# Tensor-engine schedule: slots of the side jobs in the input-projection phase, and the structure of the expert job loop

A Trainium2 kernel in raw Bass, reviewed for correctness before it was run.

## The reference

~~~python
import math
import jax, jax.numpy as jnp
from jax import lax
import numpy as np
D_MODEL = 2048
BATCH = 1
SEQ = 256
DEPTH = 1
CHUNK = 64
MIX_WIDTH = D_MODEL
CONV_CH = MIX_WIDTH // 2
SSM_CH = MIX_WIDTH - CONV_CH
CONV_WIDTH = 31
SSM_GROUP_WIDTH = 16
SSM_GROUPS = SSM_CH // SSM_GROUP_WIDTH
SSM_STATE = 64
IN_COLS = 2 * CONV_CH + 2 * SSM_CH
N_GROUPS = 4
EXPERTS_PER_GROUP = 8
TOP_K = 2
D_EXPERT = 512
EPS = 1e-6
kernel_name = 'hymba_conformer_s5_hmoe_trunk'
def rms_norm(x, g):
    xf = x.astype(jnp.float32)
    y = xf * lax.rsqrt(jnp.mean(xf * xf, axis=-1, keepdims=True) + EPS)
    return (y * g.astype(jnp.float32)).astype(x.dtype)
def layer_norm(x, g, b):
    xf = x.astype(jnp.float32)
    mu = jnp.mean(xf, axis=-1, keepdims=True)
    var = jnp.mean(jnp.square(xf - mu), axis=-1, keepdims=True)
    y = (xf - mu) * lax.rsqrt(var + EPS)
    return (y * g.astype(jnp.float32) + b.astype(jnp.float32)).astype(x.dtype)
def modulate(h, shift, scale):
    return h * (1.0 + scale[:, None, :]) + shift[:, None, :]
def conformer_conv(val, gate, dw_w, dw_b, ln_g, ln_b):
    z = val * jax.nn.sigmoid(gate)
    z = lax.conv_general_dilated(
        z, dw_w[:, None, :].astype(z.dtype), window_strides=(1,),
        padding=[(CONV_WIDTH - 1, 0)],
        dimension_numbers=('NWC', 'WIO', 'NWC'),
        feature_group_count=CONV_CH) + dw_b
    z = layer_norm(z, ln_g, ln_b)
    return jax.nn.silu(z)
def s5_ssm(u, gate, a_re, a_im, b_re, b_im, c_re, c_im, d_skip, log_dt):
    dtype = u.dtype
    bsz, seq, _ = u.shape
    f32 = jnp.float32
    uf = u.astype(f32).reshape(bsz, seq, SSM_GROUPS, SSM_GROUP_WIDTH)
    dt = jnp.exp(log_dt.astype(f32))[:, None]
    lr, li = a_re.astype(f32), a_im.astype(f32)
    mag = jnp.exp(lr * dt)
    ang = li * dt
    abar_re, abar_im = mag * jnp.cos(ang), mag * jnp.sin(ang)
    den = lr * lr + li * li
    nr, ni = abar_re - 1.0, abar_im
    f_re = (nr * lr + ni * li) / den
    f_im = (ni * lr - nr * li) / den
    br, bi = b_re.astype(f32), b_im.astype(f32)
    bb_re = f_re[..., None] * br - f_im[..., None] * bi
    bb_im = f_re[..., None] * bi + f_im[..., None] * br
    bu_re = jnp.einsum('blgh,gph->blgp', uf, bb_re)
    bu_im = jnp.einsum('blgh,gph->blgp', uf, bb_im)
    a_seq_re = jnp.broadcast_to(abar_re, (1, seq, SSM_GROUPS, SSM_STATE))
    a_seq_im = jnp.broadcast_to(abar_im, (1, seq, SSM_GROUPS, SSM_STATE))
    def combine(e1, e2):
        a1r, a1i, b1r, b1i = e1
        a2r, a2i, b2r, b2i = e2
        ar = a1r * a2r - a1i * a2i
        ai = a1r * a2i + a1i * a2r
        brr = a2r * b1r - a2i * b1i + b2r
        bii = a2r * b1i + a2i * b1r + b2i
        return (ar, ai, brr, bii)
    _, _, s_re, s_im = lax.associative_scan(combine, (a_seq_re, a_seq_im, bu_re, bu_im), axis=1)
    y = (jnp.einsum('blgp,ghp->blgh', s_re, c_re.astype(f32))
         - jnp.einsum('blgp,ghp->blgh', s_im, c_im.astype(f32)))
    y = y + uf * d_skip.astype(f32).reshape(SSM_GROUPS, SSM_GROUP_WIDTH)
    y = y.reshape(bsz, seq, SSM_CH)
    return (jax.nn.gelu(y) * jax.nn.sigmoid(gate.astype(f32))).astype(dtype)
def hier_moe(h, rg_w, rg_b, re_w, re_b, w_gate, w_up, w_down):
    bsz, seq, d = h.shape
    f32 = jnp.float32
    t = h.reshape(bsz * seq, d)
    g_logits = (t @ rg_w + rg_b).astype(f32)
    g_prob = jax.nn.softmax(g_logits, axis=-1)
    g_idx = jnp.argmax(g_logits, axis=-1)
    g_w = jnp.take_along_axis(g_prob, g_idx[:, None], axis=-1)
    e_logits = (jnp.einsum('td,gde->tge', t, re_w) + re_b).astype(f32)
    e_sel = jnp.take_along_axis(e_logits, g_idx[:, None, None], axis=1)[:, 0]
    top_v, top_i = lax.top_k(e_sel, TOP_K)
    top_w = jax.nn.softmax(top_v, axis=-1) * g_w
    e_w = jnp.sum(jax.nn.one_hot(top_i, EXPERTS_PER_GROUP, dtype=f32) * top_w[..., None], axis=1)
    comb = (jax.nn.one_hot(g_idx, N_GROUPS, dtype=f32)[:, :, None] * e_w[:, None, :]).astype(t.dtype)
    y = jnp.zeros_like(t)
    for g in range(N_GROUPS):
        a = jnp.einsum('td,edf->tef', t, w_gate[g])
        u = jnp.einsum('td,edf->tef', t, w_up[g])
        hm = jax.nn.silu(a) * u * comb[:, g, :, None]
        y = y + jnp.einsum('tef,efd->td', hm, w_down[g])
    return y.reshape(bsz, seq, d)
def setup_inputs(seed: int = 0) -> dict:
    key = jax.random.key(seed)
    ks = jax.random.split(key, 32)
    f32 = jnp.float32
    L, D = DEPTH, D_MODEL
    nrm = lambda k, shape, s: jax.random.normal(k, shape, f32) * s
    gain = lambda k, shape: 1.0 + 0.02 * jax.random.normal(k, shape, f32)
    n_idx = jnp.arange(SSM_STATE, dtype=f32)
    a_re = -0.5 + 0.01 * jax.random.normal(ks[10], (L, SSM_GROUPS, SSM_STATE), f32)
    a_im = math.pi * n_idx + 0.01 * jax.random.normal(ks[11], (L, SSM_GROUPS, SSM_STATE), f32)
    log_dt = jax.random.uniform(ks[18], (L, SSM_GROUPS), f32, math.log(1e-3), math.log(1e-1))
    return {
        'x': jax.random.normal(ks[0], (BATCH, SEQ, D), f32),
        'c': jax.random.normal(ks[1], (BATCH, D), f32),
        'w_ada': nrm(ks[2], (L, D, 6 * D), 0.5 * D ** -0.5),
        'b_ada': nrm(ks[3], (L, 6 * D), 0.02),
        'norm1_g': gain(ks[4], (L, D)),
        'w_in': nrm(ks[5], (L, D, IN_COLS), D ** -0.5),
        'conv_w': nrm(ks[6], (L, CONV_WIDTH, CONV_CH), CONV_WIDTH ** -0.5),
        'conv_b': nrm(ks[7], (L, CONV_CH), 0.02),
        'conv_ln_g': gain(ks[8], (L, CONV_CH)),
        'conv_ln_b': nrm(ks[9], (L, CONV_CH), 0.02),
        'ssm_a_re': a_re,
        'ssm_a_im': a_im,
        'ssm_b_re': nrm(ks[12], (L, SSM_GROUPS, SSM_STATE, SSM_GROUP_WIDTH), (2 * SSM_GROUP_WIDTH) ** -0.5),
        'ssm_b_im': nrm(ks[13], (L, SSM_GROUPS, SSM_STATE, SSM_GROUP_WIDTH), (2 * SSM_GROUP_WIDTH) ** -0.5),
        'ssm_c_re': nrm(ks[14], (L, SSM_GROUPS, SSM_GROUP_WIDTH, SSM_STATE), (2 * SSM_STATE) ** -0.5),
        'ssm_c_im': nrm(ks[15], (L, SSM_GROUPS, SSM_GROUP_WIDTH, SSM_STATE), (2 * SSM_STATE) ** -0.5),
        'ssm_d': nrm(ks[16], (L, SSM_CH), 1.0),
        'ssm_log_dt': log_dt,
        'out_norm_conv_g': gain(ks[17], (L, CONV_CH)),
        'out_norm_ssm_g': gain(ks[19], (L, SSM_CH)),
        'w_out': nrm(ks[20], (L, MIX_WIDTH, D), MIX_WIDTH ** -0.5),
        'norm2_g': gain(ks[21], (L, D)),
        'router_group_w': nrm(ks[22], (L, D, N_GROUPS), D ** -0.5),
        'router_group_b': nrm(ks[23], (L, N_GROUPS), 0.01),
        'router_expert_w': nrm(ks[24], (L, N_GROUPS, D, EXPERTS_PER_GROUP), D ** -0.5),
        'router_expert_b': nrm(ks[25], (L, N_GROUPS, EXPERTS_PER_GROUP), 0.01),
        'exp_w_gate': nrm(ks[26], (L, N_GROUPS, EXPERTS_PER_GROUP, D, D_EXPERT), D ** -0.5),
        'exp_w_up': nrm(ks[27], (L, N_GROUPS, EXPERTS_PER_GROUP, D, D_EXPERT), D ** -0.5),
        'exp_w_down': nrm(ks[28], (L, N_GROUPS, EXPERTS_PER_GROUP, D_EXPERT, D), D_EXPERT ** -0.5),
        'final_norm_g': gain(ks[29], (D,)),
    }
def reference(x, c, w_ada, b_ada, norm1_g, w_in, conv_w, conv_b, conv_ln_g, conv_ln_b,
              ssm_a_re, ssm_a_im, ssm_b_re, ssm_b_im, ssm_c_re, ssm_c_im, ssm_d, ssm_log_dt,
              out_norm_conv_g, out_norm_ssm_g, w_out, norm2_g,
              router_group_w, router_group_b, router_expert_w, router_expert_b,
              exp_w_gate, exp_w_up, exp_w_down, final_norm_g):
    c_act = jax.nn.silu(c)
    for l in range(DEPTH):
        mod = c_act @ w_ada[l] + b_ada[l]
        shift1, scale1, gate1, shift2, scale2, gate2 = jnp.split(mod, 6, axis=-1)
        h = modulate(rms_norm(x, norm1_g[l]), shift1, scale1)
        p = h @ w_in[l]
        o = 0
        conv_val = p[..., o:o + CONV_CH]; o += CONV_CH
        conv_gate = p[..., o:o + CONV_CH]; o += CONV_CH
        ssm_in = p[..., o:o + SSM_CH]; o += SSM_CH
        ssm_gate = p[..., o:o + SSM_CH]
        y_conv = conformer_conv(conv_val, conv_gate, conv_w[l], conv_b[l], conv_ln_g[l], conv_ln_b[l])
        y_ssm = s5_ssm(ssm_in, ssm_gate, ssm_a_re[l], ssm_a_im[l], ssm_b_re[l], ssm_b_im[l],
                       ssm_c_re[l], ssm_c_im[l], ssm_d[l], ssm_log_dt[l])
        y = jnp.concatenate([rms_norm(y_conv, out_norm_conv_g[l]),
                             rms_norm(y_ssm, out_norm_ssm_g[l])], axis=-1) @ w_out[l]
        x = x + gate1[:, None, :] * y
        h = modulate(rms_norm(x, norm2_g[l]), shift2, scale2)
        y = hier_moe(h, router_group_w[l], router_group_b[l], router_expert_w[l], router_expert_b[l],
                     exp_w_gate[l], exp_w_up[l], exp_w_down[l])
        x = x + gate2[:, None, :] * y
    return rms_norm(x, final_norm_g)
_drawn_inputs = setup_inputs
def setup_inputs(seed=0):
    import zlib
    import numpy as np
    out = dict(_drawn_inputs(seed))
    spreads = {}
    factors = {'norm1_g': 4.998,
     'conv_b': 4.071,
     'conv_ln_g': 5.516,
     'conv_ln_b': 8.0,
     'ssm_a_re': 64.0,
     'ssm_a_im': 3.22,
     'ssm_b_re': 16.407,
     'ssm_b_im': 24.891,
     'ssm_c_re': 4.102,
     'ssm_c_im': 3.747,
     'ssm_log_dt': 3.367,
     'out_norm_conv_g': 6.849,
     'out_norm_ssm_g': 5.464,
     'norm2_g': 3.822,
     'router_group_b': 7.467,
     'router_expert_b': 6.633,
     'final_norm_g': 8.095}
    for name, (base, spread) in spreads.items():
        noise = np.random.default_rng([zlib.crc32(name.encode()), seed]).standard_normal(out[name].shape)
        drawn = base * np.exp(spread * noise) if base else spread * noise
        out[name] = __import__('jax').numpy.asarray(drawn.astype(out[name].dtype))
    for name, factor in factors.items():
        out[name] = (out[name] * factor).astype(out[name].dtype)
    return out
~~~

## The kernel before

This version passed the check below.

Parts that the change does not touch are left out, as marked.

~~~python
import math
from contextlib import ExitStack
import concourse.bass as bass
from concourse import mybir
ALU = mybir.AluOpType
ACT = mybir.ActivationFunctionType
AX = mybir.AxisListType
F32 = mybir.dt.float32
I32 = mybir.dt.int32
U32 = mybir.dt.uint32
P = 128
D = 2048
T = 256
TT = T // P
KD = D // P
CH = 1024
CT_ = CH // P
TAPS = 31
PAD = TAPS - 1
G, HG, S = 64, 16, 64
PAIRS = G // 2
QUADS = PAIRS // 4
HALF = T // 2
NG, NE, F = 4, 8, 512
EXP = NG * NE
SLOTS = 64
HALF_SLOTS = SLOTS // TT
BE = 4
NB = EXP // BE
JOBS = (T // SLOTS) * NB
N = 512
EPS = 1e-6
MAGIC = 1.5 * 2.0 ** 23
TWO_PI_DOWN = 6.283185
PI_DOWN = 3.1415925
C1 = 6.28125
C2 = 0.0019350051879882812
C3 = 2 * math.pi - C1 - C2
RING = 12
UNIT = 2048
A_UNITS, B_UNITS, C_UNITS, D_UNITS = 36, 76, 32, 48
D_BASE = A_UNITS + B_UNITS + C_UNITS
assert D_BASE % RING == 0 and D_UNITS % RING == 0
A_LIST = [("scale", 0, i) for i in range(4)] + [("shift", 0, i) for i in range(4)]
for _b in range(3):
    A_LIST += [("scale", _b + 1, 0), ("scale", _b + 1, 1), ("u", _b, 0), ("scale", _b + 1, 2), ("scale", _b + 1, 3)]
    A_LIST += [("shift", _b + 1, i) for i in range(4)]
A_LIST += [("u", 3, 0)]
assert len(A_LIST) == A_UNITS
U_BANKS = [2, 3]
CHUNKS = [(1536, "gate", 4), (512, "value", 0), (1024, "gate", 0), (0, "value", 0), (2560, "u", 4),
          (3072, "out_gate", 0), (3584, "out_gate", 4)]
VALUE_1, VALUE_0, U_1 = 1, 3, 4
ADA_PARTS = [2, 3, 4, 5]
STEPS_B = 28
def ada_in_step(g):
    if g < 12:
        return 0
    return 1 if g < 16 else 3 if g < 20 else 4
ADA_FIRST = [sum(ada_in_step(x) for x in range(g)) for g in range(STEPS_B + 1)]
PART_END = [next(g for g in range(STEPS_B) if ADA_FIRST[g + 1] >= KD * (n + 1)) for n in range(3)]
DRIVE_AT = [1, 4, 11, 19, 60, 65, 70, 78]
READ_AT = [10, 17, 23, 29, 68, 73, 81, 86]
SUM_AT = [63, 74, 82]
def side_jobs(slot):
    return [("read", q) for q in range(QUADS) if READ_AT[q] == slot] + \
        [("drive", q) for q in range(QUADS) if DRIVE_AT[q] == slot] + \
        [("sum", n) for n in range(3) if SUM_AT[n] == slot]
def reads_before(slot):
    return sum(x < slot for x in READ_AT)
def sums_before(slot):
    return sum(x < slot for x in SUM_AT)
def stored_before(chunk, b):
    return 2 + 2 * (chunk - 1) + b + 1 if chunk else 0
JOB_LOADS = [(stage, pr, u2, x) for pr in range(2) for stage in range(2) for u2 in range(2) for x in range(2)] + \
    [(2, pr, u2, x) for pr in range(2) for u2 in range(2) for x in range(2)]
RING_PAIRS = RING // 2
assert len(JOB_LOADS) == D_UNITS // 2 and len(JOB_LOADS) % RING_PAIRS == 0
STEPS = [(pr, stage, u) for pr in range(2) for stage in range(2) for u in range(4)]
def trunk(nc, a, out):
    ctx = ExitStack()
    with ctx:
        def sb(name, shape, dt=F32):
            return ctx.enter_context(nc.sbuf_tensor(name, shape, dt))
        def sem(name):
            return ctx.enter_context(nc.semaphore(name))
        ring = sb("ring", [P, RING, UNIT])
        KB = 256
        arena = sb("arena", [P, 122 * KB])
        def at(kb, words, parts=P):
            o = int(kb * KB)
            return arena[0:parts, o:o + words]
        hT = at(0, 16 * KB).rearrange("p (k t) -> p k t", k=KD)
        cosT = at(16, 16 * KB).rearrange("p (q t) -> p q t", q=PAIRS)
        sinT = at(32, 16 * KB).rearrange("p (q t) -> p q t", q=PAIRS)
        uT = at(48, 8 * KB).rearrange("p (c t) -> p c t", c=CT_)
        zT = at(56, CT_ * (PAD + T)).rearrange("p (c t) -> p c t", c=CT_)
        rot = at(66, 32 * KB).rearrange("p (b w r t) -> p b w r t", b=2, w=2, r=4)
        driveT = at(98, 8 * KB).rearrange("p (c q s) -> p c q s", c=2, q=QUADS)
        readT = at(106, 8 * KB).rearrange("p (c q s) -> p c q s", c=2, q=QUADS)
        vals = at(114, 4 * KB).rearrange("p (c t) -> p c t", c=4)
        sgT = at(32, 8 * KB).rearrange("p (c t) -> p c t", c=CT_)
        xr = at(66, 16 * KB).rearrange("p (t d) -> p t d", t=TT)
        bst = at(82, 16 * KB, 32).rearrange("p (c s) -> p c s", c=2)
        cst = at(48, 4 * KB).rearrange("p (n s) -> p n s", n=16)
        cexp = at(70, 8 * KB).rearrange("p (n g s) -> p n g s", n=16, g=2)
        cwst = at(98, 4 * KB, TAPS + 1)
        vst = at(63, P, 88)
        prm = at(52, 18 * P, 32).rearrange("p (n s) -> p n s", n=18)
        btmp = at(102, 4 * KB).rearrange("p (n f) -> p n f", n=2)
        bdiag = at(114, 8 * KB).rearrange("p (c r g h) -> p c r g h", c=2, r=PAIRS, g=2)
        conv = at(16, 8 * KB).rearrange("p (c t) -> p c t", c=CT_)
        sq = at(56, 8 * KB).rearrange("p (c t) -> p c t", c=CT_)
        stat = at(114, 2 * T).rearrange("p (n t) -> p n t", n=2)
        mean_w = at(116, P)
        csum = at(117, T)
        x1sq = at(24, N)
        x1T = at(0, 16 * KB).rearrange("p (k t) -> p k t", k=KD)
        x1 = at(66, 16 * KB).rearrange("p (t d) -> p t d", t=TT)
        gate1 = at(82, 8 * KB)
        gtmp = at(90, 4 * KB).rearrange("p (b n) -> p b n", b=2)
        xT = at(16, 16 * KB).rearrange("p (k t) -> p k t", k=KD)
        x1p = at(32, 16 * KB).rearrange("p (t k q) -> p t k q", t=TT, k=KD)
        acc = x1
        yexp = [at(kb, 8 * KB).rearrange("p (n c) -> p n c", n=4) for kb in (48, 4)]
        silu = at(56, 2 * KB)
        hid = at(58, 2 * KB)
        hidT = [at(kb, 2 * KB).rearrange("p (j s) -> p j s", j=4) for kb in (60, 12)]
        onehot = at(63, KB)
        pick = at(62, KB)
        wpick = at(64, KB)
        junk = at(2, 2 * KB)
        wpickT = at(90, KB).rearrange("p (r q) -> p r q", r=2)
        EXTRA = [at(kb, 2 * UNIT) for kb in (98, 0)]
        gate2 = at(98, 8 * KB)
        fgain = at(106, 8 * KB)
        ident = sb("ident", [P, P])
        iota = sb("iota", [P, SLOTS])
        ccol = sb("ccol", [P, KD])
        modc = at(64.5, 3 * KD)
        g1, shift_bias, scale_bias = (modc[:, i * KD:(i + 1) * KD] for i in range(3))
        g2 = sb("g2", [P, KD])
        mod = sb("mod", [P, 6, KD])
        bada = sb("bada", [P, 4, KD])
        own = sb("own", [P, 32])
        modrow = sb("modrow", [P, N])
        ss = sb("ss", [P, 8])
        rstd = sb("rstd", [P, 4])
        decay = sb("decay", [P, PAIRS])
# ... lines 150 to 206 left out
        ps = ctx.enter_context(nc.psum_tensor("ps", [P, 8, N], F32))
        ab_dram = nc.dram_tensor("scale_shift_scratch", [2, D], F32, kind="Internal").ap()
        gate_dram = nc.dram_tensor("gate_scratch", [2, D], F32, kind="Internal").ap()
# ... lines 210 to 266 left out
        side_done = sem("side_bank_done")
        side_stored = sem("side_bank_stored")
        pads_ready = sem("conv_pads_ready")
        drive_done = sem("drive_done")
# ... lines 271 to 351 left out
        B_LIST = []
# ... lines 353 to 357 left out
        C_ORDER = [(n, q) for n in range(3) for q in (0, 1)] + [(n, q) for n in range(3) for q in (2, 3)] \
            + [(3, q) for q in range(4)]
        C_LIST = []
# ... lines 361 to 365 left out
        C_BASE = A_UNITS + B_UNITS
        OUT_AT = [C_BASE + C_LIST.index(("out", m)) for m in range(16)]
        GATE2_AT = [C_BASE + C_LIST.index(("gate2", i)) for i in range(KD)]
        CONSUMED = C_BASE + 16
        def consumed_by(n):
            return n + 1 - sum(x < n for x in GATE2_AT)
        OUT_BANKS = [(0, 1), (4, 5), (2, 3), (0, 1)]
        LAST_LOADS = (22, 23)
        SUM_BANKS, LAST_SUM_BANKS = (6, 4), (6, 0)
        HELD = len(EXTRA)
# ... lines 376 to 392 left out
        def _(sp):
# ... lines 394 to 477 left out
            HIDDEN, DOWN = range(0, 16), range(16, 24)
            job_loads(0, 0, HIDDEN, True)
            with sp.Fori(0, NB - 1) as j:
                job_loads(j, j * BE, DOWN)
                job_loads(j + 1, j * BE + BE, HIDDEN)
            sp.wait_ge(jobs_ready, 1)
            j_last = sp.value_load(job_last[0:1, 0:1], min_val=NB - 1, max_val=JOBS - 1)
            with sp.If(j_last > NB - 1):
                with sp.Fori(NB - 1, j_last) as j:
                    e0 = sp.value_load(jobi[0:1, bass.ds(j, 1)], min_val=0, max_val=EXP - BE)
                    job_loads(j, e0, DOWN)
                    e1 = sp.value_load(jobi[0:1, bass.ds(j + 1, 1)], min_val=0, max_val=EXP - BE)
                    job_loads(j + 1, e1, HIDDEN)
            e_last = sp.value_load(jobi[0:1, bass.ds(j_last, 1)], min_val=0, max_val=EXP - BE)
            job_loads(j_last, e_last, DOWN[:-2])
            last_units(j_last, e_last)
            for n in range(2 * TT):
                t, h = divmod(n, 2)
# ... lines 496 to 500 left out
        def _(pe):
# ... lines 502 to 607 left out
                else:
                    column_unit(n, kind, b, i)
            pe.wait_ge(c_silu, 1)
            a_unit(0)
            a_unit(1)
            a_unit(2)
            pe.wait_ge(consts_ready, 1)
            for g in range(4):
                turn_x(g)
            a_unit(3)
            for g in range(4, 8):
                turn_x(g)
            a_unit(4)
            turn_small()
            a_unit(5)
            columns(0)
            turn_router(0)
            a_unit(6)
            turn_router(1)
            a_unit(7)
            turn_b()
            columns(1)
            for n in range(8, 13):
                a_unit(n)
            turn_blocks(0)
            turn_blocks(1)
            columns(2)
            a_unit(13)
            a_unit(14)
            turn_blocks(2)
            turn_blocks(3)
            a_unit(15)
            a_unit(16)
            turn_blocks(4)
            columns(3)
            turn_blocks(5)
            for n in range(17, 20):
                a_unit(n)
            turn_blocks(6)
            for n in range(20, 22):
                a_unit(n)
            turn_blocks(7)
            columns(4)
            for n in range(22, 26):
                a_unit(n)
            columns(5)
            for n in range(26, 31):
                a_unit(n)
            columns(6)
            for n in range(31, 35):
                a_unit(n)
            columns(7)
            a_unit(35)
            def ada_unit(n, i, k):
                if k == 0:
                    if i:
                        pe.wait_ge(ada_copied, 8 + i)
                    else:
                        pe.wait_ge(chunk_stored, 1)
                s = arrived(n)
                for j in range(4):
                    last = mm(ps[32 * j:32 * j + 32, 2, :], ccol[:, k:k + 1].to_broadcast([P, 32]), ring[:, s, j * N:(j + 1) * N],
                              start=(k == 0), stop=(k == KD - 1), skip_group_check=True)
                last.then_inc(consumed, 1)
                if k == KD - 1:
                    pe.drain().then_inc(ada_done, 1)
            def chunk_unit(n, it, u, middle):
                s = arrived(n)
                for kk in range(4):
                    if kk == 2:
                        middle()
                    k = 4 * u + kk
                    for j in range(4):
                        if it and k == 0 and j % 2 == 0:
                            pe.wait_ge(chunk_stored, stored_before(it, j // 2))
                        last = mm(ps[:, j // 2, (j % 2) * T:(j % 2 + 1) * T],
                                  ring[:, s, kk * N + j * P:kk * N + (j + 1) * P], hT[:, k, :],
                                  start=(k == 0 and j % 2 == 0), stop=(k == KD - 1), skip_group_check=True)
                last.then_inc(consumed, 1)
                if u == 3:
                    pe.drain().then_inc(chunk_done, 1)
            def channel_sum(n):
                pe.wait_ge(sum_consts, 1)
                pe.wait_ge(reduced, n + 1)
                if n < 3:
                    pe.wait_ge(side_stored, reads_before(SUM_AT[n]))
                    if n:
                        pe.wait_ge(sum_kept, n)
                else:
                    pe.wait_ge(drive_read, QUADS)
                mm(ps[:, 3 if n < 3 else 7, 0:T], mean_w, csum, start=True, stop=True).then_inc(sums, 1)
            def side(slot):
                for job, q in side_jobs(slot):
                    if job == "drive":
                        pe.wait_ge(chunk_stored, q // 2 + 1 if q < 4 else 2 + 2 * U_1 + q // 2 - 1)
                        if q:
                            pe.wait_ge(drive_read, q)
                        else:
                            pe.wait_ge(bc_stored, 12)
                            pe.wait_ge(col_kept, 8)
                        for c in range(2):
                            for r in range(4):
                                rr = slice(32 * r, 32 * r + 32)
                                last = mm(ps[:, 4 + r, c * T:(c + 1) * T], driveT[rr, c, q, :], uT[rr, q, :],
                                          start=True, stop=True)
                        last.then_inc(drive_done, 1)
                    elif job == "read":
                        if q:
                            pe.wait_ge(side_stored, q)
                        else:
                            pe.wait_ge(chunk_stored, 2)
                        if sums_before(slot):
                            pe.wait_ge(sum_kept, sums_before(slot))
                        pe.wait_ge(states_ready, q + 1)
                        pe.wait_ge(skip_ready, q + 1)
                        b = q % 2
                        mm(ps[:, 3, 0:T], skip[:, :], uT[:, q, :], start=True, stop=False, skip_group_check=True)
                        for c, w, x in ((0, 0, 0), (0, 1, 1), (1, 0, 1), (1, 1, 0)):
                            for r in range(4):
                                last = mm(ps[32 * r:32 * r + 32, 3, 0:T], readT[:, c, q, 32 * r:32 * r + 32],
                                          rot[:, b, w, r, x * T:(x + 1) * T], start=False,
                                          stop=(c == 1 and w == 1), skip_group_check=True)
                        last.then_inc(side_done, 1)
                    else:
                        channel_sum(q)
            for m, (g, kind, i, k) in enumerate(B_LIST):
                n = A_UNITS + m
                if kind == "in":
                    side(3 * g)
                    chunk_unit(n, i, k, lambda: side(3 * g + 1))
                    side(3 * g + 2)
                else:
                    ada_unit(n, i, k)
            def out_units(ms):
                for m in ms:
                    c, q = C_ORDER[m]
                    s = arrived(OUT_AT[m])
                    src, k0 = (uT, 4 * q - 8) if q >= 2 else (conv, 4 * q)
                    if m == 0:
                        pe.wait_ge(chunk_stored, 16)
                        pe.wait_ge(ada_copied, 11)
                        pe.wait_ge(yc_ready, CT_)
                    if m == 2:
                        pe.wait_ge(drive_read, QUADS)
                    if m == 4:
                        pe.wait_ge(side_stored, QUADS)
                        pe.wait_ge(sum_kept, 3)
                    if m == 6:
                        pe.wait_ge(ys_ready, CT_)
                    for kk in range(4):
                        for t in range(TT):
                            if m == 12 and kk == 0:
                                pe.wait_ge(x1_ready, t + 1)
                            first = q == 0 and kk == 0
                            end = q == 3 and kk == 3
                            last = mm(ps[:, OUT_BANKS[c][t], :], src[:, k0 + kk, t * P:(t + 1) * P],
                                      ring[:, s, kk * N:(kk + 1) * N], start=first, stop=end, skip_group_check=True)
                    last.then_inc(consumed, 1)
                    if q == 3:
                        pe.drain().then_inc(out_done, 1)
            def turn_x1(n):
                for t in range(TT):
                    pe.wait_ge(x1_ready, 2 * n + t + 1)
                    for h in range(2):
                        if n:
                            pe.wait_ge(x1_kept, 2 * n + h - 1)
                        else:
                            pe.wait_ge(ab_kept, 1)
                        for i in range(2):
                            k = 4 * n + 2 * h + i
                            last = tr(ps[:, 6 + h, i * T + t * P:i * T + (t + 1) * P], x1[:, t, k * P:(k + 1) * P], P)
# ... lines 779 to 867 left out
                        unit = job_unit(i, x, first)
                        k = 4 * u + kk
                        slot = (2 * pr + x) * SLOTS
                        last = mm(ps[64 * x:64 * x + 64, stage, :], xT[:, k, slot:slot + SLOTS],
                                  unit[:, kk * N:(kk + 1) * N], start=(k == 0),
                                  stop=(k == KD - 1), skip_group_check=True)
                        if kk == 3:
                            last.then_inc(consumed, 1)
                if u == 3:
                    pe.drain().then_inc((gate_done, up_done)[stage], 1)
            def turn_hidden(j, pr):
                pe.wait_ge(hidden_ready, j * 2 + pr + 1)
                for i in range(4):
                    o = i // 2 * 2 * P + i % 2
                    last = tr(ps[:, 2 - 2 * pr, i * P:(i + 1) * P], hid[:, o:o + 2 * P - 1:2], P)
                last.then_inc(hidden_turned, 1)
            def turn_picks(j):
                pe.wait_ge(wpicks_ready, j + 1)
                for pr in range(2):
                    last = tr(ps[:, 6, pr * P:(pr + 1) * P], wpick[:, pr * P:(pr + 1) * P], P)
                last.then_inc(picks_turned, 1)
            def down(j, pr, u, last_job=False):
                if u == 0:
                    pe.wait_ge(hidden_stored, j * 2 + pr + 1)
                m = 16 + 4 * pr + u
                weights(j, m)
                if last_job and pr == 1 and u == 3:
                    last_halves()
                for n in range(4):
                    if u == 0 and pr == 1:
                        pe.wait_ge(down_stored, j * 8 + n + 1)
                    for t in range(TT):
                        for x in range(2):
                            src, dst = 64 * x + 32 * t, 64 * t + 32 * x
                            last = mm(ps[dst:dst + 32, 2 + n, :], hidT[pr][:, u, src:src + 32],
                                      job_unit(m, x, False)[:, n * N:(n + 1) * N], start=(u == 0), stop=(u == 3),
                                      skip_group_check=True)
                            if n == 3 and t == 1:
                                last.then_inc(consumed, 1)
                    if u == 3:
                        pe.drain().then_inc(down_done, 1)
            def combine(j, n, banks):
                if n == 0:
                    pe.wait_ge(scatter_ready, j + 1)
                if n >= 2:
                    pe.wait_ge(added, j * 8 + 2 * n - 2)
                for pr in range(2):
                    for t in range(TT):
                        rows = slice(64 * t, 64 * t + 64)
                        last = mm(ps[:, banks[n % 2] + t, :], wpickT[rows, pr, :], yexp[pr][rows, n, :], start=(pr == 0),
                                  stop=(pr == 1), skip_group_check=True)
                        if pr == 1:
                            last.then_inc(combined, 1)
            def job(j):
                for i in range(8):
                    down(j, i // 4, i % 4)
                    if i == 0:
                        turn_hidden(j, 1)
                        pe.wait_ge(scatter_ready, j + 1)
                    gather(j + 1, i)
                for i in range(16):
                    gate_up(j + 1, i)
                    if i == 0:
                        pe.wait_ge(down_stored, j * 8 + 8)
                        pe.wait_ge(tok_even, j * 8 + 16)
                        pe.wait_ge(tok_odd, j * 8 + 16)
                    if i < 8 and i % 2 == 0:
                        combine(j, i // 2, SUM_BANKS)
                    if i == 8:
                        turn_hidden(j + 1, 0)
                    if i == 9:
                        pe.wait_ge(added, j * 8 + 8)
                        turn_picks(j + 1)
            pe.wait_ge(x1_permuted, 8)
            gather(0, 0)
            gather(0, 1)
            for i in range(16):
                if i < 3:
                    gather(0, 2 * i + 2)
                    gather(0, 2 * i + 3)
                gate_up(0, i, True)
                if i == 8:
                    turn_hidden(0, 0)
                if i == 9:
                    turn_picks(0)
            with pe.Fori(0, NB - 1) as j:
                job(j)
            pe.wait_ge(jobs_ready, 1)
            j_last = pe.value_load(job_last[0:1, 0:1], min_val=NB - 1, max_val=JOBS - 1)
            with pe.If(j_last > NB - 1):
                with pe.Fori(NB - 1, j_last) as j:
                    job(j)
            for i in range(8):
                down(j_last, i // 4, i % 4, True)
                if i == 0:
                    turn_hidden(j_last, 1)
            for n in range(4):
                pe.wait_ge(down_stored, j_last * 8 + 4 + n + 1)
                combine(j_last, n, LAST_SUM_BANKS)
        @block.scalar
        def _(act):
            A = nc.scalar.activation
            for dst, src in (
                (ldt[:, :], a["ssm_log_dt"][0].rearrange("(r g) -> r g", g=2)),
                (prm[:, 0, :], a["ssm_a_re"][0].rearrange("(r g) s -> r (g s)", g=2)),
                (prm[:, 1, :], a["ssm_a_im"][0].rearrange("(r g) s -> r (g s)", g=2)),
            ):
                act.dma_start(dst, src).then_inc(ssm_landed, 16)
            act.wait_ge(c_landed, 16)
            A(ccol[:, :], ccol[:, :], ACT.Silu).then_inc(c_silu, 1)
            for dst, src in (
                (cwst[0:16, :], a["conv_w"][0, 0:16, :]),
                (cwst[16:TAPS, :], a["conv_w"][0, 16:TAPS, :]),
                (cwst[TAPS:TAPS + 1, :], a["conv_b"]),
            ):
                act.dma_start(dst, src).then_inc(setup_landed, 16)
            act.wait_ge(ssm_landed, 16 * 3)
            A(dt[:, :], ldt[:, :], ACT.Exp).then_inc(dt_ready, 1)
            for dst, src in (
                (vst[0:8, :], a["conv_ln_g"][0].rearrange("(c p) -> c p", p=P)),
                (vst[8:16, :], a["conv_ln_b"][0].rearrange("(c p) -> c p", p=P)),
                (vst[16:24, :], a["out_norm_conv_g"][0].rearrange("(c p) -> c p", p=P)),
                (vst[24:32, :], a["out_norm_ssm_g"][0].rearrange("(c p) -> c p", p=P)),
                (vst[32:40, :], a["ssm_d"][0].rearrange("(c p) -> c p", p=P)),
                (vst[40:56, :], a["norm1_g"][0].rearrange("(k p) -> k p", p=P)),
                (vst[56:88, :], a["b_ada"][0, 0:2 * D].rearrange("(k p) -> k p", p=P)),
            ):
                act.dma_start(dst, src).then_inc(setup_landed, 16)
            act.wait_ge(decay_in, 1)
            A(prm[:, 6, :], prm[:, 2, :], ACT.Exp).then_inc(decay_ready, 1)
            act.wait_ge(angle_in, 1)
            A(prm[:, 7, :], prm[:, 5, :], ACT.Sin).then_inc(angle_ready, 1)
            A(prm[:, 9, :], prm[:, 5, :], ACT.Abs).then_inc(angle_ready, 1)
            act.wait_ge(angle_ready, 2)
            A(prm[:, 8, :], prm[:, 9, :], ACT.Sin, scale=-1.0, bias=halfpi[0:32, :]).then_inc(angle_ready, 1)
            for dst, src in (
                (wst[:, 0:P * NG], a["router_group_w"][0].rearrange("(k p) g -> k (p g)", k=KD)),
                (wst[:, P * NG:P * (NG + NE)], a["router_expert_w"][0, 0].rearrange("(k p) e -> k (p e)", k=KD)),
                (wst[:, P * (NG + NE):P * (NG + 2 * NE)], a["router_expert_w"][0, 1].rearrange("(k p) e -> k (p e)", k=KD)),
                (wst[:, P * (NG + 2 * NE):P * (NG + 3 * NE)], a["router_expert_w"][0, 2].rearrange("(k p) e -> k (p e)", k=KD)),
                (wst[:, P * (NG + 3 * NE):P * (NG + 4 * NE)], a["router_expert_w"][0, 3].rearrange("(k p) e -> k (p e)", k=KD)),
            ):
                act.dma_start(dst, src).then_inc(wr_landed, 16)
            for t in range(TT):
                act.wait_ge(x_landed[t], 16)
                A(at(8 * t, UNIT), xr[:, t, :], ACT.Square, accum_out=ss[:, t:t + 1]).then_inc(x_squares, 1)
            act.wait_ge(x_var, 1)
            A(rstd[:, 2:4], rstd[:, 0:2], ACT.Sqrt).then_inc(x_root, 1)
            for dst, src in (
                (bst[:, 0, :], a["ssm_b_re"][0].rearrange("(r g) s h -> r (g s h)", g=2)),
                (bst[:, 1, :], a["ssm_b_im"][0].rearrange("(r g) s h -> r (g s h)", g=2)),
            ):
                act.dma_start(dst, src).then_inc(b_landed, 16)
            for dst, src in (
                (cst[:, 0:8, :], a["ssm_c_re"][0].rearrange("g (hh h) s -> (g hh) h s", hh=2)),
                (cst[:, 8:16, :], a["ssm_c_im"][0].rearrange("g (hh h) s -> (g hh) h s", hh=2)),
            ):
                act.dma_start(dst, src).then_inc(cm_landed, 16)
            def keep_x(g):
                act.wait_ge(x_turned, g + 1)
                nc.scalar.copy(hT[:, 2 * g:2 * g + 2, :].rearrange("p k t -> p (k t)"), ps[:, g % 4, :]).then_inc(x_even, 1)
            def column_copy(x):
                act.wait_ge(ada_done, x + 1)
                if x:
                    act.wait_ge(col_done, x)
                nc.scalar.copy(modrow[:, :], ps[:, 6 + x % 2, :]).then_inc(ada_copied, 1)
            def keep_drive(r):
                act.wait_ge(bc_turned, r + 1)
                c, q = r // 2, (r % 2) * 4
                nc.scalar.copy(driveT[:, c, q:q + 4, :].rearrange("p q s -> p (q s)"), ps[:, 4 + r % 2, :]).then_inc(bc_stored, 1)
            def keep_read(r):
                act.wait_ge(bc_turned, r + 1)
                act.wait_ge(blocks_zero, 2)
                c, o = (r - 4) // 2, (r % 2) * 4
                for g in range(2):
                    rows = slice(64 * g, 64 * g + 64)
                    dst = readT[rows, c, :, :].rearrange("p q s -> p (q s)").rearrange("p (n g a h) -> p g n a h", g=2, a=2, h=8)
# ... lines 1045 to 1107 left out
            def side(slot):
                for job, q in side_jobs(slot):
                    if job == "read":
                        act.wait_ge(side_done, q + 1)
                        A(uT[:, q, :], ps[:, 3, 0:T], ACT.Gelu_apprx_tanh).then_inc(side_stored, 1)
                    if job == "sum":
                        act.wait_ge(sums, q + 1)
                        if q == 0:
# ... lines 1116 to 1197 left out
            def store_hidden(j, pr):
                act.wait_ge(hidden_turned, j * 2 + pr + 1)
                nc.scalar.copy(hidT[pr].rearrange("p j s -> p (j s)"), ps[:, 2 - 2 * pr, :]).then_inc(hidden_stored, 1)
            def job(j):
                store_hidden(j, 1)
                for k in range(1, KD, 2):
# ... lines 1204 to 1216 left out
            act.dma_start(fgain, a["final_norm_g"].rearrange("(o d) -> o d", o=1).to_broadcast([P, D])).then_inc(gain_landed, 16)
            with act.Fori(0, NB - 1) as j:
                job(j)
            act.wait_ge(jobs_ready, 1)
            j_last = act.value_load(job_last[0:1, 0:1], min_val=NB - 1, max_val=JOBS - 1)
            with act.If(j_last > NB - 1):
                with act.Fori(NB - 1, j_last) as j:
                    job(j)
            store_hidden(j_last, 1)
            def final_root(t):
                act.wait_ge(fin_var, t + 1)
# ... lines 1228 to 1230 left out
            for i in range(8):
                n, t = divmod(i, TT)
                act.wait_ge(added, j_last * 8 + i + 1)
                if i:
                    act.wait_ge(fin_sq, i)
# ... lines 1236 to 1239 left out
        def _(pool):
# ... lines 1241 to 1297 left out
            pool.wait_ge(counts_ready, 1)
            rounds = JOBS // NB
            most, flag, pos, e0, r0 = (jb[:, i, :] for i in range(5))
            over = jm[:, 0, 0:EXP]
            link(gp_.memset(flag[:, 0:NB], 1.0))
            link(gp_.memset(jobtab[:, :, JOBS:], 0.0))
            for r in range(rounds):
                rb = slice(r * NB, (r + 1) * NB)
                if r:
                    link(gp_.tensor_scalar(over, counts, float(r * HALF_SLOTS), None, ALU.is_gt))
                    link(gp_.tensor_tensor(jm[:, 1, 0:16], over[:, 0:EXP:2], over[:, 1:EXP:2], ALU.add))
                    link(gp_.tensor_tensor(flag[:, rb], jm[:, 1, 0:16:2], jm[:, 1, 1:16:2], ALU.add))
                    link(gp_.tensor_scalar(flag[:, rb], flag[:, rb], 1.0, None, ALU.min))
                link(gp_.tensor_scalar(e0[:, rb], iota[:, 0:NB], float(BE), None, ALU.mult))
                link(gp_.memset(r0[:, rb], float(r * HALF_SLOTS)))
            link(gp_.memset(jm, 1.0))
# ... lines 1314 to 1337 left out
        def _(dve):
            V = nc.vector
# ... lines 1340 to 1548 left out
            dve.wait_ge(chunk_stored, 16)
            dve.wait_ge(side_stored, QUADS)
            V.tensor_tensor(uT, uT, sgT, ALU.mult).then_inc(gated, 1)
            dve.wait_ge(squares, 3)
# ... lines 1553 to 1656 left out
            PICK_STEPS = 3
# ... lines 1658 to 1698 left out
            def add(j, n, t, bank):
                cc = slice(n * N, (n + 1) * N)
                dve.wait_ge(combined, j * 8 + 2 * n + 2)
                V.tensor_tensor(acc[:, t, cc], acc[:, t, cc], ps[:, bank + t, :], ALU.add).then_inc(added, 1)
            def job(j, next_picks):
                for i in range(8):
                    if i % 4 == 3:
# ... lines 1706 to 1728 left out
            dve.wait_ge(gate2_landed, 16)
            with dve.Fori(0, NB - 2) as j:
                job(j, lambda: counted_picks(j + 2))
            def first_listed():
                dve.wait_ge(jobs_ready, 1)
                e0 = dve.value_load(jobi[0:1, NB:NB + 1], min_val=0, max_val=EXP - BE)
                dve.wait_ge(tok_odd, NB * 8)
                picks(NB, e0, jobtab[:, 1, NB:NB + 1])
            job(NB - 2, first_listed)
            j_last = dve.value_load(job_last[0:1, 0:1], min_val=NB - 1, max_val=JOBS - 1)
            with dve.If(j_last > NB - 1):
                with dve.Fori(NB - 1, j_last) as j:
                    job(j, lambda: listed_picks(j + 2))
            def final_var(t):
                dve.wait_ge(fin_sq, 2 * 3 + t + 1)
                link(V.tensor_reduce(rstd[:, t:t + 1], ss[:, 4 * t:4 * t + 4], AX.X, ALU.add))
                V.tensor_scalar(rstd[:, t:t + 1], rstd[:, t:t + 1], 1.0 / D, EPS, ALU.mult, ALU.add).then_inc(fin_var, 1)
            def final_rows(t):
                dve.wait_ge(fin_root, t + 1)
                link(V.reciprocal(rstd[:, t:t + 1], rstd[:, 2 + t:3 + t]))
                for h in range(2):
                    cc = slice(h * D // 2, (h + 1) * D // 2)
                    V.scalar_tensor_tensor(acc[:, t, cc], acc[:, t, cc], rstd[:, t:t + 1], fgain[:, cc], ALU.mult,
                                           ALU.mult).then_inc(fin_out, 1)
            store_down(j_last, 0)
            store_down(j_last, 1)
            for m in range(8):
                add(j_last, m // 2, m % 2, LAST_SUM_BANKS[m // 2 % 2])
            dve.wait_ge(gain_landed, 16)
            dve.wait_ge(added, j_last * 8 + 8)
            for t in range(TT):
                final_var(t)
            for t in range(TT):
                final_rows(t)
NAMES = ["x", "c", "w_ada", "b_ada", "norm1_g", "w_in", "conv_w", "conv_b", "conv_ln_g", "conv_ln_b", "ssm_a_re",
# ... lines 1764 to 1766 left out
def kernel(**inputs):
    import numpy as np
    import concourse.bacc as bacc
    from concourse.bass_utils import run_bass_kernel_spmd
    nc = bacc.Bacc("TRN2", target_bir_lowering=False, num_devices=1, dynamic_dma_scratch_size=1024)
    arrays, aps = {}, {}
    for name in NAMES:
        arr = np.ascontiguousarray(inputs[name])
        arrays[f"in_{name}"] = arr
        aps[name] = nc.dram_tensor(f"in_{name}", arr.shape, mybir.dt.from_np(arr.dtype), kind="ExternalInput").ap()
    out = nc.dram_tensor("out_x", [1, T, D], F32, kind="ExternalOutput").ap()
# ... lines 1778 to 1781 left out
~~~

## The change

The third channel sum moves one slot earlier, into slot 81, where it follows the SSM read of quad 6, so its result reaches the later stages sooner. The wait before a channel sum now counts reads up to and including the sum's own slot. On the tensor engine, the fixed loop over the first jobs and the conditional loop over the listed jobs become one loop to `j_last`. The job count is therefore loaded before the first trip, and the large job body is emitted once.

~~~diff
--- before.py
+++ after.py
@@ -60,9 +60,9 @@
 ADA_FIRST = [sum(ada_in_step(x) for x in range(g)) for g in range(STEPS_B + 1)]
 PART_END = [next(g for g in range(STEPS_B) if ADA_FIRST[g + 1] >= KD * (n + 1)) for n in range(3)]
 DRIVE_AT = [1, 4, 11, 19, 60, 65, 70, 78]
 READ_AT = [10, 17, 23, 29, 68, 73, 81, 86]
-SUM_AT = [63, 74, 82]
+SUM_AT = [63, 74, 81]
 def side_jobs(slot):
     return [("read", q) for q in range(QUADS) if READ_AT[q] == slot] + \
         [("drive", q) for q in range(QUADS) if DRIVE_AT[q] == slot] + \
         [("sum", n) for n in range(3) if SUM_AT[n] == slot]
@@ -689,9 +689,9 @@
             def channel_sum(n):
                 pe.wait_ge(sum_consts, 1)
                 pe.wait_ge(reduced, n + 1)
                 if n < 3:
-                    pe.wait_ge(side_stored, reads_before(SUM_AT[n]))
+                    pe.wait_ge(side_stored, reads_before(SUM_AT[n] + 1))
                     if n:
                         pe.wait_ge(sum_kept, n)
                 else:
                     pe.wait_ge(drive_read, QUADS)
@@ -949,15 +949,12 @@
                 if i == 8:
                     turn_hidden(0, 0)
                 if i == 9:
                     turn_picks(0)
-            with pe.Fori(0, NB - 1) as j:
-                job(j)
             pe.wait_ge(jobs_ready, 1)
             j_last = pe.value_load(job_last[0:1, 0:1], min_val=NB - 1, max_val=JOBS - 1)
-            with pe.If(j_last > NB - 1):
-                with pe.Fori(NB - 1, j_last) as j:
-                    job(j)
+            with pe.Fori(0, j_last) as j:
+                job(j)
             for i in range(8):
                 down(j_last, i // 4, i % 4, True)
                 if i == 0:
                     turn_hidden(j_last, 1)
~~~

## The check

The check is the build for the chip, then a run in the instruction-level simulator with its race detector on. The run must end, and the outputs must be finite and agree with the reference within bounds. The ways it can end:

A. it passes
B. a data race: two accesses to the same memory (SBUF, PSUM or DRAM) that nothing orders, a PSUM bank conflict among them
C. a semaphore race: a wait that different increments can meet, or an increment or clear that is not ordered with a wait and can change what the wait sees
D. deadlock or hang: instructions wait on each other for ever, whether the build finds the cycle, the simulator stops, or the run times out
E. NaN or inf turns up in an output or on the way
F. wrong values: finite, but they differ from the reference by more than the check allows
G. a read of memory that was never written or still holds another tile's data, or an access out of bounds
H. the build refuses the kernel: no space, an operand or instruction that the hardware rules do not allow, or a check of the builder such as low-precision accumulation
I. the chip stops the program with an error

## The review, before the run

**Order within slot 81.** `READ_AT[6]` is 81, so slot 81 now holds `("read", 6)` and `("sum", 2)`. `side_jobs` concatenates reads, drives and sums in that order. The PE and ACT `side(slot)` functions both walk this list, so both take read 6 first and sum 2 second.

**PSUM bank 3, columns 0:T.** Reads and sums share it.
- Read 6 waits for `side_stored` 6 and `sums_before(81)`. The latter counts 63 and 74, giving 2, because 81 < 81 is false. That is unchanged.
- Sum 2 must not overwrite bank 3 before ACT's Gelu has read it. The old expression, `reads_before(SUM_AT[n])`, would now give `reads_before(81)` = 6, which is too low. The new `reads_before(SUM_AT[n] + 1)` gives `reads_before(82)` = 7, the same threshold as before the move.
- For the other sums, `reads_before(64)` = 4 and `reads_before(75)` = 6, equal to the old values at 63 and 74.
- Read 7 at slot 86 waits for `sums_before(86)` = 3 in `sum_kept` and for `side_stored` 7. This is unchanged, so no bank conflict appears.

**Deadlock from the earlier sum.** Slot 81 precedes chunk unit 27 and slot 82 was in its middle.
- Between them PE runs only `arrived(n)` and the matmuls for kk 0 and 1. Neither increments a semaphore; `consumed` and `chunk_done` come at the end of the unit. Nothing that `reduced` 3 needs can come from the skipped stretch.
- `side_done` 7 is raised before the sum, so ACT can supply `side_stored` 7 while PE waits.
- The remaining question is whether ACT emits work for `reduced` 3 between its own slots 81 and 82, such as the squares or SiLU of the convolution branch. That code is not shown. PE signals nothing there, so such a placement is unlikely.

**Operands of the sum.** `csum` is guarded by `reduced` n+1 and `mean_w` by `sum_consts`. Both waits remain. The ring wait that used to precede sum 2 protected neither.

**Trip count of the merged loop.** The old ranges were [0, 7) and, when `j_last > 7`, [7, `j_last`). `value_load` bounds `j_last` to 7..31, so `Fori(0, j_last)` gives the same trips in the same order. At `j_last` = 7 it runs 0..6, and the tail handles job 7. The waits in `job(j)` are functions of j, for example `j * 8 + n + 1` and `j * 2 + pr + 1`, so counts against increments are unchanged. The body already ran under a runtime bound, and `j_last` was already live across that loop.

**The earlier `jobs_ready` wait.** This deserves the least trust. PE now stops for the job table before job 0.
- The pool waits for `counts_ready` and then runs a linked chain on `counts`, `iota` and its own tables. No visible line waits on job progress.
- No PE instruction visible in `job(j)` produces the counts. The visible DVE loop, `job(j, lambda: counted_picks(j + 2))`, is per-job work and the pool waits for `counts_ready` once, outside any loop, so DVE most likely raises it ahead of its loop.
- PE's prologue still issues gathers 0..7, all 16 gate/up units, `turn_hidden(0, 0)` and `turn_picks(0)` before the new wait. The visible consumers of job 0 are fed.
- SP keeps its static first loop and does not need the table to load weights. It stalls on ring space until PE resumes, but no cycle closes.
- The hidden ends of the pool and DVE prologues could contain a wait on job 0. That is the only hang found, and it stays unproved.

**Races on `job_last`.** PE reads it after `jobs_ready` ≥ 1, as before. The merge adds ordering to PE and removes none.

**Numerics, shapes, initialisation.** Operands, matmul start/stop flags and accumulation order within each group are unchanged. No new buffer or uninitialised read appears. PE may idle longer before job 0, which costs only time.

Chances: A 0.83, B 0.03, C 0.01, D 0.08, E 0.01, F 0.01, G 0.01, H 0.015, I 0.005.

Forecast: A

## The result

The version passed the check. It also gave the right result on a Trainium2 chip.

## An earlier try

An earlier version of this change failed with a data race:

~~~text
PsumBankConflict: PSUM bank conflict (core 0): Activation READ(ps) and the earlier PE WRITE(ps) both use PSUM bank 3, partitions 0-31, and nothing orders them: the earlier instruction is PE instruction #1179 and engine Activation is only synchronized with PE instructions through #1178. Two engines may not access one 2048-byte PSUM bank within the same 32-partition quadrant at the same time, reads included and whether or not their bytes overlap (here partitions 0-127 on PE and 0-127 on Activation): the bank is one single-ported RAM per partition and the hardware does not arbitrate. On trn2 the NEFF runs to completion and NRT reports TRAINIUM_NC_ERROR_TYPE_PSUM_COLLISION (NRT_EXEC_COMPLETED_WITH_ERR, code 1004), a colliding read can return corrupted data and a colliding Activation or DVE write is mostly dropped; measured for every pairing of a PE write, an Activation read or write and a DVE read or write in one block, clean across quadrants and across banks. Order the two with a semaphore wait, or put them on different banks. (neuron-cc's scheduler fences such pairs, in a pass concourse does not run; Tile serializes the accesses to each PSUM bank.)
[cut]
~~~

From that version to this one:

~~~diff
--- before.py
+++ after.py
@@ -684,19 +684,19 @@
                                   ring[:, s, kk * N + j * P:kk * N + (j + 1) * P], hT[:, k, :],
                                   start=(k == 0 and j % 2 == 0), stop=(k == KD - 1), skip_group_check=True)
                 last.then_inc(consumed, 1)
                 if u == 3:
                     pe.drain().then_inc(chunk_done, 1)
             def channel_sum(n):
                 pe.wait_ge(sum_consts, 1)
                 pe.wait_ge(reduced, n + 1)
                 if n < 3:
-                    pe.wait_ge(side_stored, reads_before(SUM_AT[n]))
+                    pe.wait_ge(side_stored, reads_before(SUM_AT[n] + 1))
                     if n:
                         pe.wait_ge(sum_kept, n)
                 else:
                     pe.wait_ge(drive_read, QUADS)
                 mm(ps[:, 3 if n < 3 else 7, 0:T], mean_w, csum, start=True, stop=True).then_inc(sums, 1)
             def side(slot):
                 for job, q in side_jobs(slot):
                     if job == "drive":
                         pe.wait_ge(chunk_stored, q // 2 + 1 if q < 4 else 2 + 2 * U_1 + q // 2 - 1)
~~~

## Which parts matter

Each of these was run through the same check:

- the change without its part at lines 64 to 64 (from `SUM_AT = [63, 74, 82]`) of the kernel before: passed the check
- the change without its part at lines 693 to 693 (from `pe.wait_ge(side_stored, reads_before(SUM_AT[n]))`) of the kernel before: failed with a data race ("PsumBankConflict: PSUM bank conflict (core 0): Activation READ(ps) and the earlier PE WRITE(ps) both use PSUM bank 3, partitions 0-31, and nothing orders them: the earlier instruction is PE instruction #1179 and engine Activation is only synchronized with PE instructions through #1178. Two engines may not access one 2048-byte PSUM bank within the same 32-partition quadrant at the same time, reads included and whether or not their bytes overlap (here partitions 0-127 on PE and 0-127 on Activation): the bank is one single-ported RAM per partition and the h")
- the change without its part at lines 953 to 959 (from `with pe.Fori(0, NB - 1) as j:`) of the kernel before: passed the check

## Why

**Bank 3 in slot 81.** This is the riskiest place, and the runs decide it. `READ_AT[6]` is 81 and the third entry of `SUM_AT` is now 81. In one slot PE issues the matmuls of read 6 into `ps[:, 3, 0:T]`, then the sum into the same columns. Between them ACT must run `A(uT[:, q, :], ps[:, 3, 0:T], ACT.Gelu_apprx_tanh).then_inc(side_stored, 1)` for quad 6.

The threshold that proves this Gelu has finished is `side_stored` 7. With `reads_before(SUM_AT[n] + 1)` the count is `reads_before(82)`, which takes in 10, 17, 23, 29, 68, 73 and 81, so 7. PE cannot start the sum before ACT has left the bank.

**The small slip that breaks it.** The old expression gives `reads_before(81)` = 6, because `x < slot` leaves out a read in the same slot. Read 6 has already waited for `side_stored` 6 through `pe.wait_ge(side_stored, q)`. It has also waited for `sum_kept` 2, the only other bank 3 guard in `channel_sum(2)`. Neither wait then holds the sum back.

The earlier try and the run without the part at line 693 both had this form. Both stopped with `PsumBankConflict` between an ACT read and a PE write on bank 3. The message fits the sum. The PE access covers partitions 0-127, as `ps[:, 3 if n < 3 else 7, 0:T]` does, while the read's closing matmuls each cover 32 partitions. The PE instruction named is one past the last that ACT had synchronised with, and the sum is the matmul that follows the one carrying `side_done`. The instruction numbers themselves are not counted out here.

**Why the old line held before.** With the sum at 82, `reads_before(82)` was already 7. The run with the sum left at 82 and the new expression passed, since `reads_before(83)` is also 7. The other two sums keep 4 and 6 under either form. So the move is what made the new expression necessary.

**Order inside the slot.** `side_jobs` lists reads before sums, and the `side` functions of PE and ACT both walk that list. If PE took the sum first, it would wait for `side_stored` 7 before issuing read 6, which must come first for that count to be reached. That would be a hang (not run).

Read 7, at slot 86, waits for `side_stored` 7 and for `sums_before(86)` = 3 in `sum_kept`. It therefore cannot overwrite the sum before it is kept.

**The merged job loop.** NB is 8 and `j_last` is bounded to 7..31. The old loops covered 0..6 and then 7 up to but not including `j_last`. `pe.Fori(0, j_last)` covers the same trips in the same order. Waits such as `pe.wait_ge(down_stored, j * 8 + n + 1)` are functions of j, so no count shifts. A wait counted from the start of the second loop would have shifted (not run).

**The earlier `jobs_ready` wait.** PE now needs the job table before job 0. If the table depended on a PE result issued inside `job(0)`, PE would wait at this line for work that stands after it in its own code. The passing run shows that no such cycle closes. The run that kept the two loops passed too, so the merge was not needed for correctness.

**Not settled.** Nothing printed tells whether `j_last` exceeded 7 in the runs, so trips beyond the first seven may not have been exercised. No timing is shown, so whether either change saves time is open.

## On a chip

For this version the question is answered for the inputs tried: the chip run gave the right result. A pass covers only the job counts those inputs produce, and the value of `j_last` in them is not shown (this rests on the code). A pass in the simulator without the race detector would have said less, since the Trainium skill's page "PSUM — Partial Sum Buffer" states that the chip does not arbitrate a bank collision and that colliding reads mostly return wrong data.

## The review in hindsight

The forecast was right. The deciding step was to evaluate the old wait at the new slot: "`reads_before(81)` = 6, which is too low", against 7 for the new expression, "the same threshold as before the move". The earlier try and the run without that part fail for the reason this arithmetic gives, so the review had found the one line on which the move depends.

It also established that both engines take the read before the sum, without which a threshold of 7 would hang PE. It recomputed the thresholds of the other two sums instead of assuming them unchanged.

The review placed its least trust in the earlier `jobs_ready` wait, with the largest share of the failing probability, 0.08 of 0.17, on a hang. That was a fair reading of what could be seen, and it was marked as unproved. The passing run closes it for the inputs used. No real flaw shows. One link could have been spelled out: read 6 has already met both `side_stored` 6 and `sum_kept` 2, so under the old line the sum's waits on those two would have held back nothing.

## What to carry to other kernels

When a job moves in a static schedule, evaluate every wait computed from its slot number again at the new slot. A strict "before this slot" count leaves out a job that now shares the slot. Then check whether the wait demands more than the same engine has already waited for; if it does not, and the semaphore only counts up, it orders nothing new. In PSUM, guard by bank and quadrant between accesses of different engines, the next writer after a reader and reads against reads included, because the chip does not arbitrate.
